# A change to a kernel

A Trainium2 kernel in raw Bass. Each change is traced through the code before it is run; then its result is given, and at the end why.

## The inputs

From the reference program:

~~~python
D_MODEL = 1024
BATCH = 1
SEQ = 256
DEPTH = 2
CTX_LEN = 256
GRID_W = 64
ROPE_BASE = 10000.0
EPS = 1e-6
DA_HEADS = 4
DA_DIM = 64
DA_VDIM = 2 * DA_DIM
Q_BLOCK = 128
SW_HEADS = 8
SW_KV_HEADS = 2
SW_GROUP = SW_HEADS // SW_KV_HEADS
SW_DIM = 64
WINDOW = 128
RT_HEADS = 4
RT_KDIM = 64
RT_VDIM = 128
RT_CHUNK = 128
BRANCH_W = 512
N_BRANCH = 3
SPLIT_SIZES = (
    DA_HEADS * 2 * DA_DIM, DA_HEADS * 2 * DA_DIM, DA_HEADS * DA_VDIM,
    SW_HEADS * SW_DIM, SW_KV_HEADS * SW_DIM, SW_KV_HEADS * SW_DIM,
    RT_HEADS * RT_KDIM, RT_HEADS * RT_KDIM, RT_HEADS * RT_VDIM,
    RT_HEADS * RT_VDIM,
    N_BRANCH * D_MODEL,
)
D_IN = sum(SPLIT_SIZES)
N_EXPERTS = 16
N_GROUPS = 4
EXPERTS_PER_GROUP = N_EXPERTS // N_GROUPS
TOP_K = 2
D_EXPERT = 512
kernel_name = "hybrid_diffusion_trunk_diffattn_swa_retnet_groupmoe"
_drawn_inputs = setup_inputs
def setup_inputs(seed: int = 0) -> dict:
    key = jax.random.key(seed)
    ks = jax.random.split(key, 24)
    nrm = lambda k, shape, s: jax.random.normal(k, shape, jnp.float32) * s
    L, D, E, F = DEPTH, D_MODEL, N_EXPERTS, D_EXPERT
    gamma_logit = jnp.log(2.0 ** (5.0 + jnp.arange(RT_HEADS, dtype=jnp.float32)) - 1.0)
    return {
        "x": nrm(ks[0], (BATCH, SEQ, D), 1.0),
        "c": nrm(ks[1], (BATCH, D), 1.0),
        "ctx": nrm(ks[2], (BATCH, CTX_LEN, D), 1.0),
        "c_ctx": nrm(ks[3], (D,), 1.0),
        "w_ada": nrm(ks[4], (L, D, 6 * D), 0.5 * D ** -0.5),
        "b_ada": nrm(ks[5], (L, 6 * D), 0.01),
        "norm_mix_g": 1.0 + nrm(ks[6], (L, D), 0.05),
        "norm_ffn_g": 1.0 + nrm(ks[7], (L, D), 0.05),
        "w_in": nrm(ks[8], (L, D, D_IN), D ** -0.5),
        "diff_lambda": nrm(ks[9], (L, 4, DA_DIM), 0.1),
        "diff_subln_g": 1.0 + nrm(ks[10], (L, DA_VDIM), 0.05),
        "swa_sink": nrm(ks[11], (L, SW_HEADS), 0.5),
        "ret_decay": gamma_logit + nrm(ks[12], (L, 2, RT_HEADS), 0.1),
        "ret_gn_g": 1.0 + nrm(ks[13], (L, RT_HEADS * RT_VDIM), 0.05),
        "w_branch": nrm(ks[14], (L, N_BRANCH, BRANCH_W, D), BRANCH_W ** -0.5),
        "w_out": nrm(ks[15], (L, D, D), D ** -0.5),
        "router_w": nrm(ks[16], (D, E), D ** -0.5),
        "router_b": nrm(ks[17], (E,), 0.01),
        "w_exp_gate": nrm(ks[18], (L, E, D, F), D ** -0.5),
        "w_exp_up": nrm(ks[19], (L, E, D, F), D ** -0.5),
        "w_exp_down": nrm(ks[20], (L, E, F, D), F ** -0.5),
        "final_g": 1.0 + nrm(ks[21], (D,), 0.05),
    }
def setup_inputs(seed=0):
    import zlib
    import numpy as np
    out = dict(_drawn_inputs(seed))
    spreads = {}
    factors = {'swa_sink': 8.0}
    for name, (base, spread) in spreads.items():
        noise = np.random.default_rng([zlib.crc32(name.encode()), seed]).standard_normal(out[name].shape)
        drawn = base * np.exp(spread * noise) if base else spread * noise
        out[name] = jnp.asarray(drawn.astype(out[name].dtype))
    for name, factor in factors.items():
        out[name] = (out[name] * factor).astype(out[name].dtype)
    return out
~~~

## The kernel

This version passes the check below. Parts that the changes do not touch are left out, as marked.

~~~python
import math
from contextlib import ExitStack
import numpy as np
import concourse.bass as bass
from concourse import mybir
ALU = mybir.AluOpType
ACT = mybir.ActivationFunctionType
AX = mybir.AxisListType
F32 = mybir.dt.float32
BF16 = mybir.dt.bfloat16
I32 = mybir.dt.int32
P = 128
D = 1024
KD = D // P
SEQ = 256
CTX = 256
TOK = CTX + SEQ
NT = TOK // P
XT = CTX // P
DEPTH = 2
GRID_W = 64
EPS = 1e-6
HD = 64
SCALE = HD ** -0.5
DA_H, SW_H, SW_KV, RT_H = 4, 8, 2, 4
WINDOW = P
BW = 512
KB = BW // P
# ... lines 29 to 32 left out
COLS = 256
# ... lines 34 to 38 left out
MODS = 6 * KD
# ... lines 40 to 46 stand in the diff
TAB = 384
def shape_constants():
# ... lines 49 to 51 left out
    rows, cols = (t // GRID_W).astype(np.float32), (t % GRID_W).astype(np.float32)
# ... lines 53 to 75 left out
    return c, r.reshape(P, 8 * TAB)
# ... lines 77 to 83 stand in the diff
    at = 0
# ... lines 85 to 90 left out
        last[s] = key
# ... lines 92 to 95 left out
        ada = iter(range(DIRECT if l == 0 else 0, ADA_TILES))
# ... lines 97 to 101 left out
        ada = iter(range(ADA_TILES))
# ... lines 103 to 117 left out
        at = 2 * first
# ... lines 119 to 123 left out
        self.engine, self.sem, self.n = engine, sem, 0
# ... lines 125 to 128 left out
class Moe:
    def __init__(self, sem, name):
# ... lines 131 to 135 left out
        self.silu = sem(name + "_silu_ready")
# ... lines 137 to 143 left out
        self.rows = sem(name + "_rows_in")
        self.y = sem(name + "_y_out")
def trunk(nc, x, c, ctx, c_ctx, w_ada, b_ada, norm_mix_g, norm_ffn_g, w_in, diff_lambda, diff_subln_g,
          swa_sink, ret_decay, ret_gn_g, w_branch, w_out, router_w, router_b, w_exp_gate, w_exp_up,
# ... lines 148 to 154 stand in the diff
    gate_v = w_exp_gate.rearrange("l e (k p) c -> l e p k c", p=P)
    up_v = w_exp_up.rearrange("l e (k p) c -> l e p k c", p=P)
    down_v = w_exp_down.rearrange("l e (k p) c -> l e p k c", p=P)
# ... lines 158 to 164 stand in the diff
        def sb(name, cols, dt=F32):
            return stack.enter_context(nc.sbuf_tensor(name, [P, cols], dt))
        def sem(name):
            return stack.enter_context(nc.semaphore(name))
        res = sb("residual", NT * D)[:, :].rearrange("p (t d) -> p t d", t=NT)
        hT = sb("hT", KD * TOK)[:, :].rearrange("p (k t) -> p k t", k=KD)
# ... lines 171 to 181 stand in the diff
        lgwork = sb("lgwork", 4 * DEPTH * 2 * RT_H)[:, :].rearrange("p (a n) -> p a n", a=4)
        rw = sb("rw", KD * EXPERTS)[:, :].rearrange("p (k e) -> p k e", e=EXPERTS)
# ... lines 184 to 198 left out
        tri_ones = sb("tri_ones", 2 * P, BF16)
# ... lines 200 to 209 left out
        def region(at, n):
            assert at + n <= ARENA
            return arena[:, at:at + n]
        def chunks(at, k, n=TOK):
            return region(at, k * n).rearrange("p (k t) -> p k t", k=k)
# ... lines 215 to 224 left out
        yT = chunks(2048, KD)
# ... lines 226 to 241 stand in the diff
        ffn_row = chunks(18944, 4, D)
# ... lines 243 to 246 left out
        mix_tmp = region(16896, D)
# ... lines 248 to 275 stand in the diff
        xn_turned, h_act, h_dve = sem("xn_turned"), sem("h_kept_act"), sem("h_kept_dve")
# ... lines 277 to 281 left out
        o_ready, o_kept = sem("o_ready"), sem("o_kept")
# ... lines 283 to 293 left out
        picked = [sem(f"results_of_tile{i}_in") for i in range(NT)]
        x_done, f_ready, out_done = sem("x_done"), sem("final_ready"), sem("out_done")
        y_scaled = sem("y_scaled")
        moe = Moe(sem, "moe")
# ... lines 298 to 304 stand in the diff
        rows_of = [1 if first_tile(l) else 2 for l in range(DEPTH)]
        def before(counts, l):
            return sum(counts[:l])
        def projections(l):
            lo = first_tile(l) * P
# ... lines 310 to 329 left out
            rows(CG, cg, BW, first_tile(l), "silu")
            return out
        jobs = [projections(l) for l in range(DEPTH)]
        n_act = [sum(j[6] != "dve" for j in js) for js in jobs]
        n_dve = [sum(j[6] == "dve" for j in js) for js in jobs]
        n_rope = [sum(j[6] in ("rope", "bk") for j in js) for js in jobs]
# ... lines 336 to 352 left out
        n_units = [len(u) for u in units]
# ... lines 354 to 361 left out
        def slot(n):
            s = slots[n][0]
            return ring[:, s * TILE:(s + 1) * TILE]
        def kview(n):
            return slot(n).rearrange("p (k c) -> p k c", k=KD)
        def wide(n):
            return slot(n)[:, 0:KB * COLS].rearrange("p (k c) -> p k c", k=KB)
        def expert_slot(s, k):
# ... lines 370 to 385 stand in the diff
                return (gate_ready if kind == "gate" else br_ready,
# ... lines 387 to 396 left out
        def _(sp):
# ... lines 398 to 404 stand in the diff
                    return in_v[l, :, :, GATES + COLS * j:GATES + COLS * (j + 1)]
                if kind == "branch":
                    return branch_v[l, j // 4, j % 4]
                return out_v[l, j]
            def load(n):
# ... lines 410 to 434 stand in the diff
                    mod_row(l, cnd, 4, ffn_row[:, cnd, :], ffn_in)
# ... lines 436 to 440 left out
                def first_expert(j):
                    for half in range(2):
                        sp.wait_ge(*multiplied(in_slot_before(l, 2 * ws[j] + half)))
# ... lines 444 to 489 left out
            sp.dma_start(fg_row, final_g.partition_broadcast(P)).then_inc(fg_in, 16)
            for t in range(XT, NT):
                sp.wait_ge(f_ready, t - XT + 1)
                sp.dma_start(out[0, P * (t - XT):P * (t - XT + 1), :], h_tok[:, t, :]).then_inc(out_done, 16)
            sp.wait_ge(out_done, 16 * (NT - XT))
        @block.tensor
        def _(pe):
            def product(dst, pairs):
                last = None
                for i, (a, b) in enumerate(pairs):
# ... lines 500 to 530 stand in the diff
            for l in range(DEPTH):
                t0 = first_tile(l)
                lo = t0 * P
                for u in range(NORM):
# ... lines 535 to 540 stand in the diff
                    for i in range(2):
                        last = pe.transpose(ps[:, u % 4, P * i:P * (i + 1)],
                                            xn[:, 2 * cnd + i, P * k:P * (k + 1)], ident)
# ... lines 544 to 549 stand in the diff
                for i, (wt, form, at, width, dst, tok, keep) in enumerate(jobs[l]):
# ... lines 551 to 563 left out
                    def rotate(i, raw):
                        pe.wait_ge(*kept_by(l, i))
                        if rope >= 2:
                            pe.wait_ge(rope_done, rope - 1)
# ... lines 568 to 572 left out
                    pending = (i, dst) if keep in ("rope", "bk") else None
                    if i + 1 == len(jobs[l]) or jobs[l][i + 1][0] != wt:
                        if l == 0:
# ... lines 576 to 583 stand in the diff
                    g = base + i
# ... lines 585 to 628 left out
                def outputs(i):
# ... lines 630 to 655 left out
                    last.then_inc(o_ready, 1)
                pe.wait_ge(proj_act, before(n_act, l + 1))
                pe.wait_ge(proj_dve, before(n_dve, l + 1))
# ... lines 659 to 665 stand in the diff
# ... lines 666 to 671 left out
                pe.wait_ge(o_kept, base + n_units[l])
                for b_n, b in enumerate(BRANCH_ORDER):
                    if b != 1:
                        pe.wait_ge(fin_done, 2 * l + b_n)
# ... lines 676 to 683 left out
                    for m in range(KD):
# ... lines 685 to 696 left out
                        if m == 0:
                            pe.wait_ge(oT_ready, 12 * l + 4 * b_n + 4)
                        if v >= 2:
                            pe.wait_ge(y_acc, v - 1)
                        wb = wide(branch_n)
# ... lines 702 to 709 stand in the diff
# ... lines 710 to 717 left out
                def router(t):
                    pe.wait_ge(h2_act, before(nq, l) + t - t0 + 1)
# ... lines 720 to 724 left out
                for t in range(t0, NT):
# ... lines 726 to 736 left out
                    if t > t0:
# ... lines 738 to 745 stand in the diff
# ... lines 746 to 754 left out
# ... lines 755 to 762 stand in the diff
# ... lines 763 to 806 left out
                with pe.If(largest > CAP):
# ... lines 808 to 811 left out
                    with pe.Fori(0, EXPERTS) as e:
                        with pe.Fori(1, ROUNDS) as r:
# ... lines 814 to 819 left out
# ... lines 820 to 855 stand in the diff
                for t in range(of, to):
# ... lines 857 to 866 left out
            def tile_done(l, i):
                act.wait_ge(x_done, before(nq, l) + i + 1)
            for l in range(DEPTH):
# ... lines 870 to 873 left out
                for cnd in range(2):
                    squares(ready, junk, XT * cnd, XT * (cnd + 1))
# ... lines 876 to 881 stand in the diff
                    act.wait_ge(xn_turned, NORM * l + u + 1)
                    act.activation(hT[:, k, 2 * P * cnd:2 * P * (cnd + 1)], ps[:, u % 4, 0:2 * P], ACT.Identity,
# ... lines 884 to 889 stand in the diff
                def powers(h):
                    if h == 0:
                        act.wait_ge(ret_in, 16 * (l + 1))
# ... lines 893 to 899 left out
# ... lines 900 to 905 stand in the diff
                    if keep == "silu":
# ... lines 907 to 914 stand in the diff
# ... lines 915 to 919 left out
                    if i >= 2 and units[l][i - 2][0] == "c":
                        act.wait_ge(o_ready, g - 1)
# ... lines 922 to 928 left out
                def keep_turned(i):
# ... lines 930 to 935 left out
                    act.activation(probT[:, 0:n], ps[:, 4, 0:n], ACT.Copy).then_inc(pt_act, 1)
# ... lines 937 to 939 left out
                for i in range(n_units[l]):
                    if i + 1 < n_units[l]:
# ... lines 942 to 947 stand in the diff
                        act.activation(r[:, t0:NT, :], a[:, t0:NT, :], ACT.Sqrt, bias=eps[:, :], scale=1.0 / P)\
                           .then_inc(fin_std, 1)
                for b_n, b in enumerate(BRANCH_ORDER):
                    for j in range(KB):
                        act.wait_ge(o_turned, 12 * l + 4 * b_n + j + 1)
                        src = ps[:, 4 + j % 2, P * t0:TOK]
                        dst = oT[b][:, j, P * t0:TOK]
                        if b == 1:
                            ins = act.activation(dst, src, ACT.Copy)
# ... lines 957 to 972 left out
                def keep_h2(t):
                    act.wait_ge(h2_turned, 2 * (before(nq, l) + t - t0) + 2)
                    act.activation(hT[:, 4:8, P * t:P * (t + 1)],
                                   ps[:, (2 * (t - t0) + 1) % 4, :].rearrange("p (k t) -> p k t", k=4),
                                   ACT.Copy).then_inc(h2_act, 1)
# ... lines 978 to 982 left out
# ... lines 983 to 990 stand in the diff
                                   ACT.Copy).then_inc(m.rowsT_act, 1)
                def expert(m, k, next_rows, y_before):
                    act.wait_ge(m.gate, k)
                    act.activation(silu_e[0:CAP, :], ps[0:CAP, 0, :], ACT.Silu).then_inc(m.silu, 1)
# ... lines 995 to 1024 left out
        def _(dve):
            step = Steps(dve, dve_step)
# ... lines 1027 to 1035 stand in the diff
                step(dve.tensor_tensor(lt, lv[:, :, 0, :], lv[:, :, 1, :], ALU.mult))
# ... lines 1037 to 1053 left out
                step(dve.scalar_tensor_tensor(out=acc, in0=acc, scalar=1.0, in1=s_, op0=ALU.add, op1=ALU.mult))
# ... lines 1055 to 1116 stand in the diff
                    dve.wait_ge(xn_turned, NORM * l + u + 1)
# ... lines 1118 to 1128 left out
                def roped(dst, is_bk, n):
# ... lines 1130 to 1134 left out
                    if is_bk:
                        dve.wait_ge(rope_done, n + 1)
                        for kv in range(SW_KV):
                            for half in range(2):
# ... lines 1139 to 1145 stand in the diff
                        out_ap = dst[:, tok] if form == "T" else dst[:, tok, 0:width]
# ... lines 1147 to 1151 left out
                    pending = (dst, keep == "bk") if keep in ("rope", "bk") else None
                    tile_ends = i + 1 == len(jobs[l]) or jobs[l][i + 1][0] != wt
# ... lines 1154 to 1165 stand in the diff
                    g = base + i
# ... lines 1167 to 1170 left out
                    if kind == "c":
                        if i >= 2:
                            dve.wait_ge(o_ready, g - 1)
# ... lines 1174 to 1279 left out
                for b_n, b in enumerate(BRANCH_ORDER):
                    for m in range(KD):
# ... lines 1282 to 1287 left out
                        else:
                            part = ytmp[:, v % 2, 0:TOK - lo]
                            dve.wait_ge(y_acc, v - 1)
                            step(dve.tensor_tensor(part, sg, br, ALU.mult))
                            dve.tensor_tensor(y, y, part, ALU.add).then_inc(y_acc, 1)
                        if b_n == 0 and m == 1:
# ... lines 1294 to 1301 stand in the diff
                                    ps[:, 2 * (t - t0) % 4, :].rearrange("p (k t) -> p k t", k=4)).then_inc(h2_dve, 1)
                dve.wait_ge(g1_in, 16 * before(rows_of, l + 1))
                for t in range(t0, NT):
                    cnd = int(t >= XT)
# ... lines 1306 to 1362 left out
                    step(dve.tensor_reduce(dest[:, 0:n, j:j + 1], flat(rt_a), AX.X, ALU.add))
# ... lines 1364 to 1373 stand in the diff
                       .then_inc(m.rowsT_dve, 1)
                def expert(m, k, next_rows, y_before):
                    dve.wait_ge(m.silu, k)
# ... lines 1377 to 1420 left out
            for t in range(XT, NT):
                dve.wait_ge(std_ready, roots(DEPTH, t - XT + 1))
                step(dve.reciprocal(rstd[:, t:t + 1], rstd[:, t:t + 1]))
                dve.scalar_tensor_tensor(out=h_tok[:, t, :], in0=res[:, t, :], scalar=rstd[:, t:t + 1],
# ... lines 1425 to 1430 stand in the diff
            pool.dma_start(list_d.rearrange("(p n) o -> p (n o)", p=P), zero_i[:, :]).then_inc(zeroed, 16)
            pool.wait_ge(ids_ready, 1)
            pool.wait_ge(zeroed, 16)
            def gather(m, k, rows):
                pool.dma_start(idx_i[0:CAP, :], rows, allow_slow_non_contiguous=True).then_inc(m.idx, 16)
                pool.wait_ge(m.idx, k * 16)
                pool.sem_inc(pool_step, 1)
                pool.indirect_dma_start(out=rows_e[0:CAP, :], out_offset=None, in_=h_d,
                                        in_offset=bass.IndirectOffsetOnAxis(ap=idx_i[0:CAP, 0:1], axis=0))\
                    .then_inc(m.rows, 16)
            def pick(l, results):
                for i in range(nq[l]):
                    for j in range(2):
                        pool.indirect_dma_start(out=y_tok[:, i, j, :], out_offset=None, in_=results,
                                                in_offset=bass.IndirectOffsetOnAxis(
# ... lines 1446 to 1476 left out
    shape = (P, n, width)
# ... lines 1478 to 1501 left out
~~~

## The check

Each version is built for the chip and then run in the instruction-level simulator with its race detector on. The run must end, and the outputs must be finite and agree with the reference within bounds. A version can fail by a data race, a semaphore race, a deadlock, NaN or inf, wrong values, a read of memory that it has not written, or a refusal by the build. The simulator fills memory that was never written with NaN and refuses most reads of bytes that still belong to an earlier tile.

## Change 1, to the kernel above

~~~diff
--- before.py
+++ after.py
@@ -40,7 +40,9 @@
 AQ, AK, AV, BQ, BK, BV, CQ, CK, CV, CG, GATES = (int(v) for v in np.cumsum(
     [0, 512, 512, 512, 512, 128, 128, 256, 256, 512, 512]))
 W_IN_TILES = GATES // COLS
-ADA_TILES = MODS * P // COLS
+ADA_GROUPS = 3
+ADA_TILES = ADA_GROUPS * KD
+ADA_W = MODS * P // ADA_GROUPS
 DIRECT = 8
 C_ID, C_COS, C_SIN, C_PERM, C_TRI, C_ONE, C_MUP, C_MLO, C_E, C_PRI, C_END = (int(v) for v in np.cumsum(
     [0, P, SEQ, SEQ, P, P, P, P, P, EXPERTS, EXPERTS]))
@@ -77,7 +79,7 @@
 def first_tile(l):
     return 0 if l < DEPTH - 1 else XT
 def ada_after(j):
-    return min(DIRECT + max(j + 1, 0) + min(j + 1, 2), ADA_TILES)
+    return min(DIRECT + 2 * max(j, 0), ADA_TILES)
 def weight_tiles():
     order, slots, expert_slots = [], [], []
     last, fills = [None] * RING, [0] * RING
@@ -148,7 +150,7 @@
           w_exp_down, final_g, consts, ret_consts, out):
     order, slots, expert_slots = weight_tiles()
     place = {key: n for n, key in enumerate(order)}
-    ada_v = w_ada.rearrange("l (k p) (j c) -> l j p k c", p=P, c=COLS)
+    ada_v = w_ada.rearrange("l (k p) (g c) -> l g k p c", p=P, g=ADA_GROUPS)
     in_v = w_in.rearrange("l (k p) c -> l p k c", p=P)
     branch_v = w_branch.rearrange("l b (k p) (h c) -> l b h p k c", p=P, c=COLS)
     out_v = w_out.rearrange("l (k p) (h c) -> l h p k c", p=P, c=COLS)
@@ -158,7 +160,7 @@
     list_d = nc.dram_tensor("slot_tokens", (TOK * EXPERTS, 1), I32, kind="Internal").ap()
     h_d = nc.dram_tensor("moe_rows", (TOK, D), F32, kind="Internal").ap()
     y_d = nc.dram_tensor("moe_results", (TOK * EXPERTS, D), F32, kind="Internal").ap()
-    mod_d = nc.dram_tensor("mod_rows", (DEPTH, 2 * MODS, P), F32, kind="Internal").ap()
+    mod_d = nc.dram_tensor("mod_rows", (DEPTH, 2, 2 * ADA_W), F32, kind="Internal").ap()
     list_v = list_d.rearrange("(q e) o -> e q o", e=EXPERTS)
     y_v = y_d.rearrange("(q e) d -> e q d", e=EXPERTS)
     with ExitStack() as stack:
@@ -171,11 +173,11 @@
         ring = sb("ring", RING * TILE)
         cst = sb("cst", C_END)
         ret_tab = sb("ret_tab", RT_H * 2 * TAB)[:, :].rearrange("p (h j u) -> p h j u", h=RT_H, j=2)
-        mods = sb("mods", DEPTH * 2 * MODS)[:, :].rearrange("p (l c m) -> p l c m", l=DEPTH, c=2)
-        b_col = sb("b_col", DEPTH * MODS)
-        NCOL = 2 * KD + 4 * KD + DEPTH + DEPTH * KB
+        mods = sb("mods", DEPTH * 2 * 2 * KD)[:, :].rearrange("p (l c m) -> p l c m", l=DEPTH, c=2)
+        gain = sb("gain", DEPTH * 512)[:, :].rearrange("p (l n) -> p l n", l=DEPTH)
+        NCOL = DEPTH + DEPTH * KB
         p_col = sb("p_col", NCOL)
-        condT = sb("condT", KD * 2)[:, :].rearrange("p (k c) -> p k c", c=2)
+        cond = sb("cond", KD * 32)[:, :].rearrange("p (k c) -> p k c", c=32)
         sink = sb("sink", DEPTH * SW_H)
         rbias = sb("rbias", EXPERTS)
         loggam = sb("loggam", DEPTH * 2 * RT_H)
@@ -226,16 +228,18 @@
         sig = chunks(15872, 2, TOK)
         ytmp = chunks(16896, 2)
         xn = chunks(18944, NT, D)
-        junk = region(14336, 512).bitcast(BF16)
+        junk = region(6144, 512).bitcast(BF16)
         ret_c = region(15872, 8 * TAB).rearrange("p (a u) -> p a u", a=4)
         ret_t = chunks(23040, 2, 2 * TAB)
         lam_in = region(0, DEPTH * 4 * HD)
         lam_t = region(512, DEPTH * 2 * HD)
         rows_in = chunks(1024, 2, P)
-        ada_sums = [(chunks(20480, 2, COLS), chunks(24576, 2, COLS)), (chunks(8192, 2, COLS), chunks(18432, 2, COLS))]
-        ada_early = chunks(2048, 2, COLS)
-        def ada_sum(l, j):
-            return ada_early if (l, j) in ((0, 3), (0, 7)) else ada_sums[l][j % 2]
+        bias_at = ((2048, 13824, 14336), (8192, 8704, 9216))
+        mod_at = ((24576, 14848, 15360), (9728, 10240, 10752))
+        def bias_rows(l, g, n=1):
+            return chunks(bias_at[l][g], n, 512)
+        def mod_rows(l, g, n=1):
+            return chunks(mod_at[l][g], n, 512)
         scoreT = region(3072, TOK)
         g_row = chunks(23040, 2, D)
         fg_row = region(18944, D)
@@ -248,28 +252,27 @@
         fin_tmp = region(17920, BW)
         y_tok = region(3072, 2 * NT * D).rearrange("p (t c d) -> p t c d", t=NT, c=2)
         silu_e, hid_e, hidT_e = region(14336, FE), region(14848, FE), chunks(15360, KF, P)
-        mod_sb = sb('mod_sb', P)
         ident = cst[:, C_ID:C_ID + P]
         cosT, sinT = cst[:, C_COS:C_COS + SEQ], cst[:, C_SIN:C_SIN + SEQ]
         perm, ones = cst[:, C_PERM:C_PERM + P], cst[:, C_ONE:C_ONE + P]
         below, every = tri_ones[:, 0:P], tri_ones[:, P:2 * P]
         m_up, m_lo = cst[:, C_MUP:C_MUP + P], cst[:, C_MLO:C_MLO + P]
         e_num, pri = cst[:, C_E:C_E + EXPERTS], cst[:, C_PRI:C_PRI + EXPERTS]
-        PARAMS = 12
-        PC_MIX, PC_FFN = 2 * KD, 2 * KD + DEPTH * KD
-        PC_SUB, PC_GN = 2 * KD + 2 * DEPTH * KD, 2 * KD + 2 * DEPTH * KD + DEPTH
+        PARAMS = 7
+        PC_SUB, PC_GN = 0, DEPTH
         ps = stack.enter_context(nc.psum_tensor("ps", [P, 8, 512], F32))
         param_in, x_in, const_in, ret_in = sem("param_in"), sem("x_in"), sem("const_in"), sem("ret_in")
         slot_in = [sem(f"slot{s}_in") for s in range(RING)]
         expert_in = [sem(f"expert_{name}_in") for name in ("gate", "up", "down")]
-        ada_parts = sem("ada_parts")
         ada_ready = sem("ada_ready")
+        ident_in, cond_in, bias_in = sem("ident_in"), sem("cond_in"), [sem(f"bias{n}_in") for n in range(3)]
+        rows_zeroed, mods_row = sem("rows_zeroed"), sem("mods_row_ready")
         eps_set = sem("eps_set")
         cols_turned, cols_kept = sem("cols_turned"), sem("cols_kept")
         cond_ready, lam_ready = sem("cond_ready"), sem("lam_ready")
         lam_exp, gam_ready = sem("lam_exp"), sem("gam_ready")
-        mods_a, mods_b = sem("mods_a_ready"), sem("mods_b_ready")
-        mods_turned, mods_kept, mods_out = sem("mods_turned"), sem("mods_kept"), sem("mods_out")
+        mods_a = sem("mods_a_ready")
+        mods_turned, mods_out = sem("mods_turned"), sem("mods_out")
         ret_pow, ret_done = sem("ret_pow"), sem("ret_done")
         sq_ready, std_ready, xn_ready = sem("sq_ready"), sem("std_ready"), sem("xn_ready")
         rstd_ready = sem("rstd_ready")
@@ -298,7 +301,7 @@
         more = [Moe(sem, f"more{l}") for l in range(DEPTH)]
         more_w = [[sem(f"more{l}_slot{s}_in") for s in range(3)] for l in range(DEPTH)]
         more_go = [sem(f"more{l}_go") for l in range(DEPTH)]
-        dve_step, pool_step, ada_step = sem("dve_step"), sem("pool_step"), sem("ada_step")
+        dve_step, pool_step = sem("dve_step"), sem("pool_step")
         nq = [NT - first_tile(l) for l in range(DEPTH)]
         def roots(l, n):
             return sum(2 + q for q in nq[:l]) + n
@@ -370,16 +373,12 @@
             return ring[:, 2 * s * TILE:2 * (s + 1) * TILE].rearrange("p (k c) -> p k c", k=k)
         def arrived(eng, n):
             return eng.wait_ge(slot_in[slots[n][0]], 16 * slots[n][1])
-        def direct(l, j):
-            return l == 0 and j < DIRECT and j % 2 == 0
-        def in_parts(l, j):
-            return sum(not direct(m, i) for m in range(l + 1) for i in range(ADA_TILES) if (m, i) <= (l, j))
         GB = 3 * KD
         NORM = 2 * KD
         def multiplied(key):
             kind, l, j = key
             if kind == "ada":
-                return (ada_ready, ADA_TILES * l + j + 1) if direct(l, j) else (ada_parts, in_parts(l, j))
+                return ada_ready, ADA_TILES * l + j + 1
             if kind == "in":
                 return proj_ready, before(n_jobs, l) + sum(job[0] <= j for job in jobs[l])
             if kind in ("gate", "branch"):
@@ -398,7 +397,7 @@
             def source(key):
                 kind, l, j = key
                 if kind == "ada":
-                    return ada_v[l, j]
+                    return ada_v[l, j // KD, j % KD]
                 if kind == "in":
                     return in_v[l, :, :, COLS * j:COLS * (j + 1)]
                 if kind == "gate":
@@ -410,25 +409,23 @@
                 s, _, last = slots[n]
                 if last is not None:
                     sp.wait_ge(*multiplied(last))
-                sp.dma_start(wide(n) if order[n][0] == "branch" else kview(n), source(order[n]))\
+                to = {"branch": wide, "ada": slot}.get(order[n][0], kview)
+                sp.dma_start(to(n), source(order[n]))\
                   .then_inc(slot_in[s], 16)
             def expert_tile(l, e, j, s, arrival):
                 sp.dma_start(expert_slot(s, KF if j == 2 else KD), (gate_v, up_v, down_v)[j][l, e])\
                   .then_inc(arrival, 16)
             def mod_row(l, cond, m, dst, done):
-                src = mod_d[l, cond * MODS + m * KD:cond * MODS + (m + 1) * KD, :].rearrange("k c -> (k c)")
-                sp.dma_start(dst, src.partition_broadcast(P)).then_inc(done, 16)
+                sp.dma_start(dst, mod_d[l, cond, D * (m - 2):D * (m - 1)].partition_broadcast(P)).then_inc(done, 16)
             n = 0
             for l in range(DEPTH):
                 t0 = first_tile(l)
                 conds = (0, 1) if t0 == 0 else (1,)
                 while order[n] != ("out", l, 0):
-                    if n == 2:
-                        sp.wait_ge(param_in, 16 * PARAMS)
                     load(n)
                     n += 1
                 sp.wait_ge(oT_ready, 12 * (l + 1))
-                sp.wait_ge(mods_out, 16 * (l + 1))
+                sp.wait_ge(mods_out, 32 * (l + 1))
                 for cnd in conds:
                     mod_row(l, cnd, 2, g_row[:, cnd, :], g1_in)
                 for cnd in conds:
@@ -500,31 +497,23 @@
                     last = pe.matmul(dst, a, b, start=(i == 0), stop=(i == len(pairs) - 1))
                 return last
             def ada_tile(l, j):
-                if direct(l, j):
-                    n = place[("ada", l, j)]
-                    arrived(pe, n)
-                    w = kview(n)
-                    for i in range(COLS // P):
-                        m = COLS // P * j + i
-                        last = product(ps[:, 7, 2 * m:2 * m + 2],
-                                       [(w[:, k, P * i:P * (i + 1)], condT[:, k, :]) for k in range(KD)])
-                else:
-                    pe.wait_ge(ada_parts, in_parts(l, j))
-                    for i in range(COLS // P):
-                        for cnd in range(2):
-                            at = 2 * (COLS // P * j + i) + cnd
-                            last = pe.matmul(ps[:, 7, at:at + 2], ada_sum(l, j)[:, cnd, P * i:P * (i + 1)], ones[:, 0:2],
-                                             start=True, stop=True)
+                g, k = divmod(j, KD)
+                n = place[("ada", l, j)]
+                if k == 0 and ADA_GROUPS * l + g > 0:
+                    pe.wait_ge(mods_row, ADA_GROUPS * l + g)
+                arrived(pe, n)
+                for c in range(4):
+                    last = pe.matmul(ps[32 * c:32 * (c + 1), 7, :], cond[:, k, :], slot(n)[:, 512 * c:512 * (c + 1)],
+                                     start=(k == 0), stop=(k == KD - 1))
                 last.then_inc(ada_ready, 1)
             def mods_turn(l):
-                pe.wait_ge(mods_b, l + 1)
-                pe.transpose(ps[0:2 * MODS, 6, 0:P], mods[:, l, :, :].rearrange("p c m -> p (c m)"), ident)\
-                  .then_inc(mods_turned, 1)
-            pe.wait_ge(const_in, 16)
-            pe.wait_ge(param_in, 16 * PARAMS)
-            pe.transpose(ps[:, 0, 0:DEPTH * MODS], rows_in[0:DEPTH * MODS, 0, :], ident[0:DEPTH * MODS, 0:DEPTH * MODS])\
-              .then_inc(cols_turned, 1)
-            pe.transpose(ps[:, 1, 0:NCOL], rows_in[0:NCOL, 1, :], ident[0:NCOL, 0:NCOL]).then_inc(cols_turned, 1)
+                pe.wait_ge(mods_row, ADA_GROUPS * l + 1)
+                for q in range(4):
+                    last = pe.transpose(ps[:, 6, P * q:P * (q + 1)], mod_rows(l, 0)[:, 0, P * q:P * (q + 1)], ident)
+                last.then_inc(mods_turned, 1)
+            pe.wait_ge(ident_in, 16)
+            pe.wait_ge(cond_in, 32)
+            pe.transpose(ps[:, 0, 0:2 * KD], rows_in[0:2 * KD, 0, :], ident[0:2 * KD, 0:2 * KD]).then_inc(cols_turned, 1)
             pe.wait_ge(cond_ready, 1)
             for j in range(DIRECT):
                 ada_tile(0, j)
@@ -535,6 +524,8 @@
                     cnd, k = divmod(u, KD)
                     if k == 0:
                         pe.wait_ge(xn_ready, NT * l + 2 * cnd + 2)
+                    if u == 4 and l == 0:
+                        mods_turn(0)
                     if u >= 4:
                         v = NORM * l + u - 4
                         pe.wait_ge(h_act if v % 2 else h_dve, v // 2 + 1)
@@ -544,6 +535,9 @@
                     last.then_inc(xn_turned, 1)
                 pe.wait_ge(h_act, KD * (l + 1))
                 pe.wait_ge(h_dve, KD * (l + 1))
+                if l == 0:
+                    pe.wait_ge(param_in, 16 * PARAMS)
+                    pe.transpose(ps[:, 6, 0:NCOL], rows_in[0:NCOL, 1, :], ident[0:NCOL, 0:NCOL]).then_inc(cols_turned, 1)
                 rope = before(n_rope, l)
                 pending = None
                 ada = DIRECT
@@ -576,8 +570,6 @@
                             while ada < ada_after(wt - 1):
                                 ada_tile(0, ada)
                                 ada += 1
-                if l == 0:
-                    mods_turn(0)
                 base = before(n_units, l)
                 def scores(i):
                     kind, h, t = units[l][i]
@@ -659,7 +651,8 @@
                 pe.wait_ge(rope_done, before(n_rope, l + 1))
                 pe.wait_ge(bk_done, l + 1)
                 if l == 0:
-                    pe.wait_ge(mods_kept, 1)
+                    pe.wait_ge(mods_row, ADA_GROUPS)
+                    pe.wait_ge(cols_kept, 1)
                 scores(0)
                 scores(1)
                 for i in range(n_units[l]):
@@ -702,8 +695,14 @@
                         last = product(ps[:, 2 + v % 2, lo:TOK],
                                        [(wb[:, k, P * (m % 2):P * (m % 2 + 1)], oT[b][:, k, lo:TOK]) for k in range(KB)])
                         last.then_inc(br_ready, 1)
-                        if l + 1 < DEPTH and KD * b_n + m:
-                            ada_tile(l + 1, KD * b_n + m - 1)
+                        if l + 1 < DEPTH:
+                            j = KD * b_n + m - 1
+                            if j == KD + 2:
+                                mods_turn(l + 1)
+                            if j >= 0:
+                                ada_tile(l + 1, j)
+                            if j == ADA_TILES - 2:
+                                ada_tile(l + 1, j + 1)
                 def turn_h2(t):
                     pe.wait_ge(h2_ready, before(nq, l) + t - t0 + 1)
                     for half in range(2):
@@ -738,8 +737,6 @@
                         turn_h2(t - 1)
                     if t > t0 + 1:
                         router(t - 2)
-                if l + 1 < DEPTH:
-                    ada_tile(l + 1, ADA_TILES - 1)
                 router(NT - 2)
                 turn_h2(NT - 1)
                 router(NT - 1)
@@ -755,8 +752,9 @@
                 product(ps[:, 5, 64:64 + EXPERTS], [(every, assign[:, s, :]) for s in range(nq[l])])\
                     .then_inc(placed, 1)
                 pe.wait_ge(count_ready, l + 1)
-                if l == 0:
-                    mods_turn(1)
+                if l + 1 < DEPTH:
+                    pe.wait_ge(mods_row, ADA_GROUPS * (l + 2))
+                    pe.wait_ge(mods_a, l + 2)
                 def turn_rows(m, k):
                     pe.wait_ge(m.rows, k * 16)
                     for j in range(KD):
@@ -820,36 +818,47 @@
                             pe.wait_ge(m.y_dve, k)
                             pe.nop().then_inc(more_go[l], 1)
                 pe.nop()
-        def keep_mods(act, l):
-            act.wait_ge(mods_turned, l + 1)
-            act.activation(mod_sb[0:2 * MODS, :], ps[0:2 * MODS, 6, 0:P], ACT.Copy).then_inc(mods_kept, 1)
-            act.wait_ge(mods_kept, l + 1)
-            act.dma_start(mod_d[l], mod_sb[0:2 * MODS, :]).then_inc(mods_out, 16)
+        def quarters(rows, cnd):
+            return rows.rearrange("(c r) g n -> r c g n", r=32)[cnd]
+        def store_mods(act, l):
+            act.wait_ge(mods_row, ADA_GROUPS * (l + 1))
+            for cnd in range(2):
+                act.dma_start(mod_d[l, cnd, :].rearrange("(g c n) -> c g n", g=2, c=4),
+                              quarters(mod_rows(l, 1, 2), cnd)).then_inc(mods_out, 16)
+        def load_bias(act, l, g, n, done):
+            for cnd in range(2):
+                act.dma_start(quarters(bias_rows(l, g, n), cnd),
+                              b_ada[l, ADA_W * g:ADA_W * (g + n)].rearrange("(g c n) -> c g n", g=n, c=4)).then_inc(done, 16)
         @block.scalar
         def _(act):
-            act.dma_start(cst[:, :], consts).then_inc(const_in, 16)
-            act.dma_start(rows_in[0:DEPTH * MODS, 0, :], b_ada.rearrange("l (m c) -> (l m) c", c=P)).then_inc(param_in, 16)
-            at = 0
-            for src in (c.rearrange("b (k c) -> (b k) c", c=P), c_ctx.rearrange("(k c) -> k c", c=P),
-                        norm_mix_g.rearrange("l (k c) -> (l k) c", c=P), norm_ffn_g.rearrange("l (k c) -> (l k) c", c=P),
-                        diff_subln_g, ret_gn_g.rearrange("l (k c) -> (l k) c", c=P)):
-                act.dma_start(rows_in[at:at + src.shape[0], 1, :], src).then_inc(param_in, 16)
-                at += src.shape[0]
-            for dst, src in ((sink[:, :], swa_sink.rearrange("l h -> (l h)")), (rbias[:, :], router_b),
-                             (loggam[:, :], ret_decay.rearrange("l f h -> (l f h)")),
-                             (lam_in, diff_lambda.rearrange("l a d -> (l a d)"))):
-                act.dma_start(dst, src.partition_broadcast(P)).then_inc(param_in, 16)
-            act.dma_start(rw, router_w.rearrange("(k p) e -> p k e", p=P)).then_inc(param_in, 16)
-            act.wait_ge(cols_turned, 2)
-            act.activation(b_col[:, :], ps[:, 0, 0:DEPTH * MODS], ACT.Copy).then_inc(cols_kept, 1)
-            for cnd, at in ((0, KD), (1, 0)):
-                ins = act.activation(condT[:, :, cnd], ps[:, 1, at:at + KD], ACT.Silu)
-                if cnd == 1:
-                    ins.then_inc(cond_ready, 1)
-            act.activation(p_col[:, :], ps[:, 1, 0:NCOL], ACT.Copy).then_inc(cols_kept, 1)
+            act.dma_start(rows_in[0:KD, 0, :], c_ctx.rearrange("(k c) -> k c", c=P)).then_inc(cond_in, 16)
+            act.dma_start(rows_in[KD:2 * KD, 0, :], c.rearrange("b (k c) -> (b k) c", c=P)).then_inc(cond_in, 16)
+            act.dma_start(cst[:, 0:P], consts[:, 0:P]).then_inc(ident_in, 16)
             act.dma_start(res[:, 0:XT, :], ctx.rearrange("b (t p) d -> p (b t) d", p=P)).then_inc(x_in, 16)
             act.dma_start(res[:, XT:NT, :], x.rearrange("b (t p) d -> p (b t) d", p=P)).then_inc(x_in, 16)
-            act.dma_start(ret_c, ret_consts.rearrange("p (a u) -> p a u", a=4)).then_inc(ret_in, 16)
+            act.wait_ge(rows_zeroed, 4)
+            load_bias(act, 0, 0, 1, bias_in[0])
+            for cnd in range(2):
+                for at, src in ((0, norm_ffn_g), (P // 2, norm_mix_g)):
+                    act.dma_start(gain[at:at + P // 2, :, :].rearrange("(c r) l n -> r c l n", r=32)[cnd],
+                                  src.rearrange("l (c n) -> c l n", c=2)).then_inc(bias_in[0], 16)
+            act.wait_ge(cols_turned, 1)
+            for cnd, at in ((1, 0), (0, KD)):
+                ins = act.activation(cond[:, :, 1 - cnd], ps[:, 0, at:at + KD], ACT.Silu)
+            ins.then_inc(cond_ready, 1)
+            def late_params():
+                act.dma_start(cst[:, P:C_END], consts[:, P:C_END]).then_inc(const_in, 16)
+                at = 0
+                for src in (diff_subln_g, ret_gn_g.rearrange("l (k c) -> (l k) c", c=P)):
+                    act.dma_start(rows_in[at:at + src.shape[0], 1, :], src).then_inc(param_in, 16)
+                    at += src.shape[0]
+                for dst, src in ((sink[:, :], swa_sink.rearrange("l h -> (l h)")), (rbias[:, :], router_b),
+                                 (loggam[:, :], ret_decay.rearrange("l f h -> (l f h)")),
+                                 (lam_in, diff_lambda.rearrange("l a d -> (l a d)"))):
+                    act.dma_start(dst, src.partition_broadcast(P)).then_inc(param_in, 16)
+                act.dma_start(rw, router_w.rearrange("(k p) e -> p k e", p=P)).then_inc(param_in, 16)
+                load_bias(act, 0, 1, 2, bias_in[1])
+                act.dma_start(ret_c, ret_consts.rearrange("p (a u) -> p a u", a=4)).then_inc(ret_in, 16)
             sq = 0
             def squares(ready, junk_at, of, to=NT):
                 nonlocal sq
@@ -876,6 +885,8 @@
                     act.wait_ge(rstd_ready, 2 * l + cnd + 1)
                     for t in range(XT * cnd, XT * (cnd + 1)):
                         act.activation(xn[:, t, :], res[:, t, :], ACT.Copy, scale=rstd[:, t:t + 1]).then_inc(xn_ready, 1)
+                if l == 0:
+                    late_params()
                 act.wait_ge(mods_a, l + 1)
                 for u in range(1, NORM, 2):
                     cnd, k = divmod(u, KD)
@@ -884,6 +895,8 @@
                                    bias=mods[:, l, cnd, k:k + 1], scale=mods[:, l, cnd, KD + k:KD + k + 1])\
                        .then_inc(h_act, 1)
                 if l == 0:
+                    act.wait_ge(cols_turned, 2)
+                    act.activation(p_col[:, :], ps[:, 6, 0:NCOL], ACT.Copy).then_inc(cols_kept, 1)
                     act.wait_ge(lam_ready, 1)
                     act.activation(lam[:, 4:8], lam[:, 0:4], ACT.Exp).then_inc(lam_exp, 1)
                     act.activation(lgwork[:, 1, :], lgwork[:, 0, :], ACT.Exp).then_inc(lam_exp, 1)
@@ -900,6 +913,10 @@
                 for i, (wt, form, at, width, dst, tok, keep) in enumerate(jobs[l]):
                     if 1 <= wt <= RT_H and jobs[l][i - 1][0] != wt:
                         powers(wt - 1)
+                    if (l, wt) == (0, W_IN_TILES - 3) and jobs[l][i - 1][0] != wt:
+                        store_mods(act, 0)
+                    if (l, keep) == (0, "silu") and jobs[l][i - 1][6] != "silu":
+                        act.wait_ge(mods_out, 32)
                     if keep == "dve":
                         continue
                     act.wait_ge(proj_ready, before(n_jobs, l) + i + 1)
@@ -907,8 +924,6 @@
                         act.activation(dst[:, tok, :], ps[:, i % 4, 0:width], ACT.Silu).then_inc(proj_act, 1)
                     else:
                         act.activation(dst[:, tok], ps[:, i % 4, 0:tok.stop - tok.start], ACT.Copy).then_inc(proj_act, 1)
-                if l == 0:
-                    keep_mods(act, 0)
                 base = before(n_units, l)
                 def exps(i):
                     kind, h, t = units[l][i]
@@ -942,6 +957,9 @@
                         keep_turned(i + 1)
                     if i + 2 < n_units[l]:
                         exps(i + 2)
+                if l + 1 < DEPTH:
+                    act.wait_ge(o_ready, base + n_units[l])
+                    load_bias(act, l + 1, 0, 3, bias_in[2])
                 def branch_roots():
                     act.wait_ge(fin_sq, 2 * (l + 1))
                     for a, r in ((ssc, rsc), (ssh, rsh)):
@@ -983,8 +1001,8 @@
                 act.wait_ge(logits, before(nq, l + 1))
                 act.activation(scoreT[0:EXPERTS, 0:P * nq[l]], ps[0:EXPERTS, 6, 0:P * nq[l]], ACT.Sigmoid)\
                    .then_inc(scored, 1)
-                if l == 0:
-                    keep_mods(act, 1)
+                if l + 1 < DEPTH:
+                    store_mods(act, l + 1)
                 def keep_rows(m, k):
                     act.wait_ge(m.rowsT, k)
                     act.activation(rowsT_e[:, 0:4, 0:CAP], ps[:, 2, :].rearrange("p (k t) -> p k t", k=4)[:, :, 0:CAP],
@@ -1027,9 +1045,9 @@
             def bc(ap, *shape):
                 return ap.broadcast_to(shape)
             dve.memset(eps[:, :], EPS).then_inc(eps_set, 1)
-            dve.wait_ge(const_in, 16)
-            dve.tensor_copy(tri_ones[:, :], cst[:, C_TRI:C_TRI + 2 * P])
             def mixers_constants():
+                dve.wait_ge(const_in, 16)
+                dve.tensor_copy(tri_ones[:, :], cst[:, C_TRI:C_TRI + 2 * P])
                 dve.wait_ge(param_in, 16 * PARAMS)
                 lv = lam_in.rearrange("p (n a d) -> p n a d", a=2, d=HD)
                 lt = lam_t.rearrange("p (n d) -> p n d", d=HD)
@@ -1055,62 +1073,42 @@
                 step(dve.tensor_scalar(acc, acc, 2.0, None, ALU.mult))
                 dve.scalar_tensor_tensor(out=loggam[:, :], in0=loggam[:, :], scalar=0.0, in1=acc,
                                          op0=ALU.min, op1=ALU.subtract).then_inc(gam_ready, 1)
-                dve.wait_ge(cols_kept, 2)
+                dve.wait_ge(cols_kept, 1)
                 for l in range(DEPTH):
                     init = 0.8 - 0.6 * math.exp(-0.3 * l)
                     step(dve.tensor_scalar(p_col[:, PC_SUB + l:PC_SUB + l + 1], p_col[:, PC_SUB + l:PC_SUB + l + 1],
                                            1.0 - init, None, ALU.mult))
-            def modulation(l, lo, hi, scale_at, gain_at, done):
-                m = mods[:, l, :, lo:hi]
-                src = ps[:, 7, 0:2 * MODS].rearrange("p (m c) -> p c m", c=2)[:, :, lo:hi]
-                b = b_col[:, MODS * l + lo:MODS * l + hi].unsqueeze(1)
-                step(dve.tensor_tensor(m, src, bc(b, P, 2, hi - lo), ALU.add))
-                m = mods[:, l, :, scale_at:scale_at + KD]
-                g = p_col[:, gain_at + KD * l:gain_at + KD * (l + 1)].unsqueeze(1)
-                dve.scalar_tensor_tensor(out=m, in0=m, scalar=1.0, in1=bc(g, P, 2, KD), op0=ALU.add, op1=ALU.mult)\
-                   .then_inc(done, 1)
+            def modulation(l, g):
+                if l:
+                    dve.wait_ge(bias_in[2], 32)
+                else:
+                    dve.wait_ge(bias_in[min(g, 1)], 32 if g else 96)
+                dve.wait_ge(ada_ready, ADA_TILES * l + KD * (g + 1))
+                row = mod_rows(l, g)[:, 0, :]
+                ins = dve.tensor_tensor(row, ps[:, 7, :], bias_rows(l, g)[:, 0, :], ALU.add)
+                if g != 1:
+                    step(ins)
+                    part = slice(P // 2, P) if g == 0 else slice(0, P // 2)
+                    ins = dve.scalar_tensor_tensor(out=row[part, :], in0=row[part, :], scalar=1.0, in1=gain[part, l, :],
+                                                   op0=ALU.add, op1=ALU.mult)
+                ins.then_inc(mods_row, 1)
+            def keep_mods(l):
+                dve.wait_ge(mods_turned, l + 1)
+                dve.tensor_copy(mods[:, l, :, :].rearrange("p r (c q) -> p r c q", c=4),
+                                ps[:, 6, :].rearrange("p (q c r) -> p r c q", q=4, c=4)[:, 0:2, :, :]).then_inc(mods_a, 1)
             def inverse_roots(l, cnd):
                 dve.wait_ge(std_ready, roots(l, cnd + 1))
                 part = rstd[:, XT * cnd:XT * (cnd + 1)]
                 dve.reciprocal(part, part).then_inc(rstd_ready, 1)
-            ada_steps = 0
-            def ada_tile(l, j):
-                nonlocal ada_steps
-                if direct(l, j):
-                    return
-                n = place[("ada", l, j)]
-                arrived(dve, n)
-                last = j - 4 if l == 0 and j < DIRECT else j - 2
-                if last >= 0:
-                    dve.wait_ge(ada_ready, ADA_TILES * l + last + 1)
-                for k in range(KD):
-                    for cnd in range(2):
-                        acc, w, by = ada_sum(l, j)[:, cnd, :], kview(n)[:, k, :], condT[:, k, cnd:cnd + 1]
-                        if k == 0:
-                            ins = dve.tensor_scalar(acc, w, by, None, ALU.mult)
-                        else:
-                            dve.wait_ge(ada_step, ada_steps - 1)
-                            ins = dve.scalar_tensor_tensor(out=acc, in0=w, scalar=by, in1=acc, op0=ALU.mult, op1=ALU.add)
-                        if (k, cnd) == (KD - 1, 1):
-                            ins.then_inc(ada_parts, 1)
-                        else:
-                            ins.then_inc(ada_step, 1)
-                            ada_steps += 1
             for l in range(DEPTH):
                 t0 = first_tile(l)
                 lo = P * t0
                 if l == 0:
-                    dve.wait_ge(cond_ready, 1)
-                    for j in range(DIRECT // 2):
-                        ada_tile(0, j)
-                if l == 0:
                     inverse_roots(0, 0)
                 inverse_roots(l, 1)
                 if l == 0:
-                    for j in range(DIRECT // 2, DIRECT):
-                        ada_tile(0, j)
-                    dve.wait_ge(ada_ready, DIRECT)
-                    modulation(0, 0, 2 * KD, KD, PC_MIX, mods_a)
+                    modulation(0, 0)
+                    keep_mods(0)
                 dve.wait_ge(mods_a, l + 1)
                 for u in range(0, NORM, 2):
                     cnd, k = divmod(u, KD)
@@ -1139,7 +1137,7 @@
                                 ins = dve.tensor_copy(bkT[HD * half:HD * (half + 1), kv, :],
                                                       dst[HD * kv:HD * (kv + 1), :])
                                 step(ins) if (kv, half) != (1, 1) else ins.then_inc(bk_done, 1)
-                rope, pending, ada = before(n_rope, l), None, DIRECT
+                rope, pending = before(n_rope, l), None
                 for i, (wt, form, at, width, dst, tok, keep) in enumerate(jobs[l]):
                     if keep == "dve":
                         dve.wait_ge(proj_ready, before(n_jobs, l) + i + 1)
@@ -1154,12 +1152,9 @@
                     if tile_ends and 1 <= wt <= RT_H:
                         table(wt - 1)
                     if l == 0 and tile_ends:
-                        while ada < ada_after(wt):
-                            ada_tile(0, ada)
-                            ada += 1
-                if l == 0:
-                    dve.wait_ge(ada_ready, ADA_TILES)
-                    modulation(0, 2 * KD, MODS, 4 * KD, PC_FFN, mods_b)
+                        for g in range(1, ADA_GROUPS):
+                            if ada_after(wt - 2) < KD * (g + 1) <= ada_after(wt - 1):
+                                modulation(0, g)
                 base = before(n_units, l)
                 def maxima(i):
                     kind, h, t = units[l][i]
@@ -1294,8 +1289,12 @@
                             finish(2)
                         if b_n == 0 and m == 3:
                             finish(0)
-                        if l + 1 < DEPTH:
-                            ada_tile(l + 1, KD * b_n + m)
+                        if l + 1 < DEPTH and m == 1 and b_n > 0:
+                            modulation(l + 1, b_n - 1)
+                        if l + 1 < DEPTH and (b_n, m) == (1, 4):
+                            keep_mods(l + 1)
+                if l + 1 < DEPTH:
+                    modulation(l + 1, ADA_GROUPS - 1)
                 def keep_h2(t):
                     dve.wait_ge(h2_turned, 2 * (before(nq, l) + t - t0) + 1)
                     dve.tensor_copy(hT[:, 0:4, P * t:P * (t + 1)],
@@ -1364,10 +1363,6 @@
                 dve.tensor_copy(dest_i[:, 0:2 * n], dest[:, 0:n, :].rearrange("p t j -> p (t j)")).then_inc(dest_ready, 1)
                 step(dve.tensor_reduce(top[:, 0, 0:1], ps[:, 5, 64:64 + EXPERTS], AX.X, ALU.max))
                 dve.tensor_copy(count_i[:, :], top[:, 0, 0:1]).then_inc(count_ready, 1)
-                if l + 1 < DEPTH:
-                    dve.wait_ge(ada_ready, ADA_TILES * (l + 2))
-                    modulation(l + 1, 0, 2 * KD, KD, PC_MIX, mods_a)
-                    modulation(l + 1, 2 * KD, MODS, 4 * KD, PC_FFN, mods_b)
                 def keep_rows(m, k):
                     dve.wait_ge(m.rowsT, k)
                     dve.tensor_copy(rowsT_e[:, 4:8, 0:CAP], ps[:, 3, :].rearrange("p (k t) -> p k t", k=4)[:, :, 0:CAP])\
@@ -1425,6 +1420,10 @@
                                          in1=fg_row, op0=ALU.mult, op1=ALU.mult).then_inc(f_ready, 1)
         @block.gpsimd
         def _(pool):
+            pool.memset(cond[:, :, :], 0).then_inc(rows_zeroed, 1)
+            pool.memset(bias_rows(0, 0)[:, 0, :], 0).then_inc(rows_zeroed, 1)
+            pool.memset(gain[:, :, :], 0).then_inc(rows_zeroed, 1)
+            pool.memset(bias_rows(0, 1, 2), 0).then_inc(rows_zeroed, 1)
             pool.memset(zero_i[:, :], 0).then_inc(zero_ready, 1)
             pool.iota(tok_i[:, :], pattern=[[P, NT]], base=0, channel_multiplier=1).then_inc(ids_ready, 1)
             pool.wait_ge(zero_ready, 1)
~~~

### Trace

**Step 1. Hunks in order.**
- Constants: `ADA_GROUPS = 3`, `ADA_TILES = 24`, `ADA_W = 2048`. A new `ada_after` changes the order of ring tiles.
- DRAM: `ada_v` becomes `l g k p c`, and `mod_d` becomes (2, 2, 4096).
- SBUF: `mods` is halved, `gain` and `cond` [P, 8, 32] are added, and `b_col`, `condT` and `mod_sb` go.
- Arena: `junk` moves from 14336 to 6144. Bias rows sit at 2048, 13824, 14336 (layer 0) and 8192, 8704, 9216 (layer 1). Mod rows sit at 24576, 14848, 15360 and 9728, 10240, 10752.
- Semaphores: `ident_in`, `cond_in`, `bias_in`, `rows_zeroed` and `mods_row` are added. `ada_parts`, `ada_step`, `mods_b` and `mods_kept` go.
- SP: ada tiles load through `slot`. `mods_out` counts 32 per layer, and the `param_in` wait goes.
- PE: `ada_tile` accumulates in bank 7, in four partition quadrants. `mods_turn` transposes into bank 6, and the parameter transpose is later.
- ACT: the parameter loads split, with `load_bias`, `store_mods` and `late_params`.
- DVE: `modulation(l, g)` and `keep_mods(l)`. Pool: four memsets.

**Step 2. Does the matmul give the right numbers?** `ps[32 * c:32 * (c + 1), 7, :]` takes `cond[:, k, :]` (K=128, M=32) and `slot(n)[:, 512 * c:512 * (c + 1)]`. The output is 512 fp32, one bank. Each c has its own quadrant, and the Trainium skill's PSUM page says `first_mm` clears bits per bank and quadrant, so four open groups do not disturb each other. start is true at k=0 and stop at k=7. Rows 2 to 31 of each quadrant become zero through the zeroed columns of `cond`. ACT waits `rows_zeroed` 4 before its Silu writes, and PE waits `cond_ready`. Column 0 comes from rows 0..7 (c_ctx) and column 1 from rows 8..15 (c); before, too, column 0 was c_ctx and column 1 was c.

**Step 3. Layout of rows and columns.** Partition 32c+r, column n holds group column 512c+n. In group 0, c=2,3 is the scale: `slice(P // 2, P)` with norm_mix at 64. In group 2, c=0,1 is the ffn scale: `slice(0, P // 2)` with norm_ffn at 0. Transpose q puts row[32c+r, 128q+p] at ps[p, 128q+32c+r]. The copy lands it in m = 4c+q, and 512c+128q = 128m, which agrees. `mod_d` holds groups 1 and 2 in order, and `D * (m - 2)` gives 0 for m=2 and 3072 for m=5. Correct.

**Step 4. Counts at the start.** `bias_in[0]` receives 2 + 4 DMAs = 96, as waited. `bias_in[1]` gets 32 and `bias_in[2]` gets 32. `param_in` gets 2+4+1 = 7. NCOL is 2+8 = 10 rows. `cond_in` is 32. All match.

**Step 5. Constants without a PE wait.** PE no longer waits `const_in`, yet `perm` is in the late part of `cst`. DMA issue order alone does not show that load complete. DVE waits `const_in` in `mixers_constants` before it signals lambda. ACT waits `lam_ready` before its projection keeps, and `rotate` waits `kept_by`. The route through `act.wait_ge(lam_ready, 1)` orders it for keeps done by ACT.

**Step 6. Can the layer 0 groups lock up?** PE issues ada tiles 0..7, then norm transposes u=0..3. At u=4 it waits `mods_row` 1. DVE gives that after `ada_ready` 8 and the bias, with no need of u≥4, then `keep_mods(0)` gives `mods_a`. Group 1: `ada_after(4)` = 16, so PE ends it at wt=5 and DVE modulates at wt=5. Tile 16 at wt=6 waits `mods_row` 2. Group 2 ends at wt=9 of 15, and `store_mods` comes at wt=12. The order moves forward.

**Step 7. Layer 1 groups.** At (b_n=1, m=0) PE does j=7, and DVE modulates at (1,1). j=8 at (1,1) waits `mods_row` 4 after its `br_ready` increment, so DVE can reach it. `mods_turn(1)` is at j=10, (1,3), and `keep_mods(1)` at (1,4). j=15 is at (2,0), with modulation at (2,1). j=22 and 23 are at (2,7), with the last modulation after the loop. No cycle.

**Step 8. Bank 6.** PE waits h_dve 8 before the parameter transpose, and DVE read the mods first. `scores` waits `cols_kept` 1. That closes it.

**Step 9. WAR on layer 0 mod rows.** `store_mods(act, 0)` reads 14848..15872. ACT waits `mods_out` 32 before the first silu keep, so that read is finished before ACT reuses the gate area.

**Step 10. Is the layer 1 store guarded the same way?** `mod_rows(1, 1, 2)` is 10240..11264. `y_tok = region(3072, 2 * NT * D)` covers 3072..11264, and tile 3, choice 1 is exactly 10240..11264. Pool's `pick(0, ...)` writes it by DMA. The read's completion shows only in `mods_out`, and SP waits for 64 only in layer 1, at `sp.wait_ge(mods_out, 32 * (l + 1))`. Formerly the source was `mod_sb`, private storage. No printed line orders this read with pool's write. Later DMAs on the ACT queue that nobody waits for would not help, since the skill's DMA page says completion is not FIFO per issuing engine. In time the gap is long, but no semaphore closes it.

**Step 11. The moved `junk`.** It now covers 6144..6656. `y_tok` tile t, choice c starts at 3072+2048t+1024c, so 6144 is tile 1, choice 1, its first half. In layer 1, ACT runs `squares(ready, junk, XT * cnd, XT * (cnd + 1))`. The helper `tile_done(l, i)` waits `x_done` for i+1 tiles only. If `ready` is that per-tile wait (its definition is left out), ACT squares tile 0 once `x_done` counts tile 0. It then writes 6144..6656 while DVE may be adding `y_tok[:, 1, 1, :]`. At 14336 `junk` lay outside `y_tok`. `sq_ready` orders nothing here. The same shape recurs at the final norm, if it takes `junk` too. Damaged values would follow, but the unordered access is met first.

**Step 12. Rest.** Stale partitions of the layer 1 bias rows reach only unused transpose columns and are taken from earlier arena data. Other tenants of 9216..11264 in the branch phase are not printed.

**Step 13. Weighing.** Arithmetic, counts and progress hold. Two reuses of arena bytes inside `y_tok` lack a printed ordering: the `junk` write against tile 1's results, and the layer 1 `store_mods` read against the gather. The first comes close in time and the second is unordered by any shown wait. The forecast is a data race, with some doubt left by the unseen `ready` and pool lines.

Verdict before the run: it fails with a data race (chance of passing: 27 in 100).

### Result

The version was refused by the build.

~~~text
AssertionError: Cannot rearrange SBTensorHandle or PSumTensorHandle across different partitions
  line 832, in trunk: @block.scalar
  line 840, in _: load_bias(act, 0, 0, 1, bias_in[0])
  line 830, in load_bias: act.dma_start(quarters(bias_rows(l, g, n), cnd),
  line 822, in quarters: return rows.rearrange("(c r) g n -> r c g n", r=32)[cnd]
~~~

## Trying a fix

The message stops at line 840, `load_bias(act, 0, 0, 1, bias_in[0])`; line 822 in `quarters` rearranges `"(c r) g n -> r c g n"`. It splits the 128 partitions of an SBUF view into c = 4 and r = 32 and moves r in front, so dim 0 would no longer be the partitions. The change added this helper, and the same split in the `gain` loads and in `store_mods`. A repair has to name partitions 32c+cnd through dim 0 alone. One DMA per quarter does so with contiguous slices of one row, while the split stays on the DRAM side. Counts follow: `load_bias` and `store_mods` each issue 8 DMAs, 128; `gain` also gets 8, so `bias_in[0]` reaches 256. All waits on these semaphores must move with them.

~~~diff
--- before.py
+++ after.py
@@ -426,5 +426,5 @@
                     n += 1
                 sp.wait_ge(oT_ready, 12 * (l + 1))
-                sp.wait_ge(mods_out, 32 * (l + 1))
+                sp.wait_ge(mods_out, 128 * (l + 1))
                 for cnd in conds:
                     mod_row(l, cnd, 2, g_row[:, cnd, :], g1_in)
@@ -819,15 +819,18 @@
                             pe.nop().then_inc(more_go[l], 1)
                 pe.nop()
-        def quarters(rows, cnd):
-            return rows.rearrange("(c r) g n -> r c g n", r=32)[cnd]
+        def quarter(rows, c, cnd):
+            return rows[32 * c + cnd:32 * c + cnd + 1, :, :]
         def store_mods(act, l):
             act.wait_ge(mods_row, ADA_GROUPS * (l + 1))
             for cnd in range(2):
-                act.dma_start(mod_d[l, cnd, :].rearrange("(g c n) -> c g n", g=2, c=4),
-                              quarters(mod_rows(l, 1, 2), cnd)).then_inc(mods_out, 16)
+                for q in range(4):
+                    act.dma_start(mod_d[l, cnd, :].rearrange("(g c n) -> c g n", g=2, c=4)[q:q + 1, :, :],
+                                  quarter(mod_rows(l, 1, 2), q, cnd)).then_inc(mods_out, 16)
         def load_bias(act, l, g, n, done):
             for cnd in range(2):
-                act.dma_start(quarters(bias_rows(l, g, n), cnd),
-                              b_ada[l, ADA_W * g:ADA_W * (g + n)].rearrange("(g c n) -> c g n", g=n, c=4)).then_inc(done, 16)
+                for q in range(4):
+                    act.dma_start(quarter(bias_rows(l, g, n), q, cnd),
+                                  b_ada[l, ADA_W * g:ADA_W * (g + n)].rearrange("(g c n) -> c g n", g=n, c=4)[q:q + 1, :, :])\
+                       .then_inc(done, 16)
         @block.scalar
         def _(act):
@@ -841,6 +844,7 @@
             for cnd in range(2):
                 for at, src in ((0, norm_ffn_g), (P // 2, norm_mix_g)):
-                    act.dma_start(gain[at:at + P // 2, :, :].rearrange("(c r) l n -> r c l n", r=32)[cnd],
-                                  src.rearrange("l (c n) -> c l n", c=2)).then_inc(bias_in[0], 16)
+                    for q in range(2):
+                        act.dma_start(quarter(gain, at // 32 + q, cnd),
+                                      src.rearrange("l (c n) -> c l n", c=2)[q:q + 1, :, :]).then_inc(bias_in[0], 16)
             act.wait_ge(cols_turned, 1)
             for cnd, at in ((1, 0), (0, KD)):
@@ -917,5 +921,5 @@
                         store_mods(act, 0)
                     if (l, keep) == (0, "silu") and jobs[l][i - 1][6] != "silu":
-                        act.wait_ge(mods_out, 32)
+                        act.wait_ge(mods_out, 128)
                     if keep == "dve":
                         continue
@@ -1081,7 +1085,7 @@
             def modulation(l, g):
                 if l:
-                    dve.wait_ge(bias_in[2], 32)
+                    dve.wait_ge(bias_in[2], 128)
                 else:
-                    dve.wait_ge(bias_in[min(g, 1)], 32 if g else 96)
+                    dve.wait_ge(bias_in[min(g, 1)], 128 if g else 256)
                 dve.wait_ge(ada_ready, ADA_TILES * l + KD * (g + 1))
                 row = mod_rows(l, g)[:, 0, :]
~~~

No printed line splits the partition dimension any more, and source and destination of each DMA have the same shape: [1, n, 512], or [1, DEPTH, 512] for `gain`. The four waits match the new totals of 256, 128 and 128. A missed wait in a left-out line would be the new risk. The larger risk is old: the refusal came before any run, so the arena reuses of steps 10 and 11 may still show as a data race. Chance of passing: 36 in 100.

The patched version failed with a data race.

~~~text
RaceCondition: Single-core race (core 0)
WRITE(arena) without proper synchronization with prior op READ(arena) that updates mods_out to 144, but this WRITE only waited on mods_out >= 128. Both are SDMA packets (numbered per (queue, engine) ring, over the whole run, in the order their producers registered them): prior is packets on HWDGE queue of Activation (qActDynamicHW) engines 0,1 (#54 on engine 0); current is packets on SWDGE queue 0 (qPoolDynamic) engines 0,1,2,3,4,5,6,7,8,9,10,11,12,13,14,15 (#48 on engine 0): different DMA queues, and nothing but a waited semaphore orders packets across queues. Remedy: wait the earlier DMA's s [cut]
[cut]
~~~

### A second try, on top of the first

The first fault is gone: the version builds and runs, and a race shows that the refusal hid. Step 10 named it. The prior READ, which takes `mods_out` to 144, is the first layer 1 store DMA on the Activation queue. `mod_rows(1, 1, 2)` is 10240..11264, which tile 3, choice 1 of `y_tok` covers exactly. The WRITE on qPoolDynamic is then likely `pick(0, ...)`; it inherits only `mods_out` 128. The rest is cut. Pool must wait for the full 256 before the gathers of layer 0; that is where the bytes change owner. Step 11 names the same slip: `junk` at 6144 lies in tile 1, choice 1, and ACT writes it in layer 1. Only the first norm of layer 0 needs the moved place, so the first norm of layer 1 returns to 14336.

~~~diff
--- before.py
+++ after.py
@@ -229,5 +229,5 @@
         ytmp = chunks(16896, 2)
         xn = chunks(18944, NT, D)
-        junk = region(6144, 512).bitcast(BF16)
+        junk, junk_first = region(14336, 512).bitcast(BF16), region(6144, 512).bitcast(BF16)
         ret_c = region(15872, 8 * TAB).rearrange("p (a u) -> p a u", a=4)
         ret_t = chunks(23040, 2, 2 * TAB)
@@ -886,5 +886,5 @@
                         tile_done(l - 1, t - first_tile(l - 1))
                 for cnd in range(2):
-                    squares(ready, junk, XT * cnd, XT * (cnd + 1))
+                    squares(ready, junk if l else junk_first, XT * cnd, XT * (cnd + 1))
                     act.wait_ge(rstd_ready, 2 * l + cnd + 1)
                     for t in range(XT * cnd, XT * (cnd + 1)):
@@ -1443,4 +1443,5 @@
                     .then_inc(m.rows, 16)
             def pick(l, results):
+                pool.wait_ge(mods_out, 128 * min(l + 2, DEPTH))
                 for i in range(nq[l]):
                     for j in range(2):
~~~

All 16 stores add up to 256, so the wait covers every read of 10240..11264. It cannot lock up: ACT issues the layer 1 stores before its expert work, after `mods_row` 6, which needs nothing from `pick`. At 14336 `junk` is clear of `y_tok`, as in the passing version, and layer 0's bias rows there are consumed by then. Risks are left-out users of `junk` or of the moved rows' arena bytes, and races in layer 1 not yet reached. Chance of passing: 77 in 100.

The patched version passed the check.

The run confirms that the view was the refused fault and that the wait for `mods_out` 256 orders the layer 1 stores before the gathers; the patched version was not run on a chip. The patch cures both. It gives up the two-DMA form of a bias or mod transfer, now 8. The `junk` hunk was not tested alone, and its need rests on the left-out `ready`.

## Why change 1 failed

In raw Bass the builder refuses a rearrange that splits and moves the partition dimension of an SBUF or PSUM view when it is called, before a later index can reduce it to a few partitions. The rule comes from the message; the Trainium skill's SBUF page gives a related one, that an operand's partitions come from dim 0 alone. The printed rearranges of the kernel before the change leave the partition dimension of such views whole, and those that split a leading dimension act on DRAM tensors.

The second rule is about reuse. A DMA that reads bytes counts as finished, for another queue, only through a waited semaphore, here its own completion count. Before the change the stores read `mod_sb`, which no other tile shared, so the gathers into `y_tok` needed no such wait. Once the source became arena bytes, the wait had to cover layer 1's stores as well, before layer 0's gathers.

On a chip. The build refuses this version, so no program exists and nothing reaches a chip.

The trace in hindsight. Step 1 named `load_bias` and `store_mods`, but no step tested `quarters` as an operand. Step 4 counted the DMAs that use it and step 10 followed its read; both took the view as legal. The doubt was in the printed code: `(c r)` sits on the partition dimension of `chunks(...)`, and the skill's DMA page warns of a view of a like kind, `(k p) f -> p k f`.

Step 10 holds: once the refusal was gone, the second run met a race that fits it. Step 11's race over `junk` was not shown by any run, and the patched version moves those writes away. The verdict named a data race, and one was there, but a refusal by the build comes before any run, so the first result was another.

Step 1 also says that `mods` is halved. It goes from `DEPTH * 2 * MODS` = 192 columns to `DEPTH * 2 * 2 * KD` = 64, a third. The slip has no part in either fault.

To carry over. When a change adds a rearranged view of an SBUF or PSUM tensor, check whether the pattern splits or moves the partition dimension, even if a later index would reduce it to a plain strided set of partitions. Do this before tracing semaphores or races. When a change moves a DMA's source from private storage into shared bytes, find the wait on that DMA's completion before the next writer.
